# Prompt retention: moving the per-chunk state update from VectorE to TensorE accumulation with a ScalarE copy

A Trainium2 kernel in raw Bass, reviewed for correctness before it was run.

## The reference

~~~python
import jax, jax.numpy as jnp
from jax import lax
import numpy as np
D_MODEL = 1024
BATCH = 1
SEQ = 2048
DEPTH = 1
DEC_BATCH = 8
DEC_SEQ = 1
PAST_LEN = 16384
PAGE_SIZE = 128
HEAD_DIM = 128
RET_HEADS = 4
RET_W = RET_HEADS * HEAD_DIM
MLA_HEADS = 4
MLA_NOPE = 128
MLA_ROPE = 64
MLA_V = 128
MLA_W = MLA_HEADS * MLA_V
Q_LORA = 384
KV_LORA = 256
MEM_HEADS = 4
MEM_W = MEM_HEADS * HEAD_DIM
N_MEM = 256
D_MIX = RET_W + MLA_W + MEM_W
RET_CHUNK = 128
Q_BLOCK = 128
ROPE_BASE = 10000.0
EPS = 1e-6
MLA_SCALE = (MLA_NOPE + MLA_ROPE) ** -0.5
MEM_SCALE = HEAD_DIM ** -0.5
IN_SIZES = (RET_W, RET_W, RET_W, Q_LORA, KV_LORA, MLA_ROPE, MEM_W, D_MIX)
D_IN = RET_W * 3 + Q_LORA + KV_LORA + MLA_ROPE + MEM_W + D_MIX
kernel_name = 'hybrid_retention_mla_memory_step'
def _split_cols(z, sizes):
    out, o = [], 0
    for s in sizes:
        out.append(z[..., o:o + s])
        o += s
    return out
def rms_norm(x, g):
    xf = x.astype(jnp.float32)
    y = xf * lax.rsqrt(jnp.mean(xf * xf, axis=-1, keepdims=True) + EPS)
    return (y * g.astype(jnp.float32)).astype(x.dtype)
def rope(x, pos):
    d = x.shape[-1]
    inv = ROPE_BASE ** (-jnp.arange(0, d, 2, dtype=jnp.float32) / d)
    ang = pos.astype(jnp.float32)[:, None] * inv[None, :]
    if x.ndim == 4:
        ang = ang[:, None, :]
    c = jnp.cos(ang).astype(x.dtype)
    s = jnp.sin(ang).astype(x.dtype)
    x1, x2 = x[..., : d // 2], x[..., d // 2:]
    return jnp.concatenate([x1 * c - x2 * s, x2 * c + x1 * s], axis=-1)
def retention(q, k, v, state0):
    B, T, H, dk = q.shape
    dv = v.shape[-1]
    chunk = RET_CHUNK if T % RET_CHUNK == 0 else T
    n = T // chunk
    f32 = jnp.float32
    log_g = jnp.log1p(-jnp.exp2(-5.0 - jnp.arange(H, dtype=f32)))
    idx = jnp.arange(chunk, dtype=f32)
    diff = idx[:, None] - idx[None, :]
    intra = jnp.where(diff[None] >= 0, jnp.exp(jnp.maximum(diff, 0.0)[None] * log_g[:, None, None]), 0.0)
    q_dec = jnp.exp((idx[:, None] + 1.0) * log_g[None, :])
    k_dec = jnp.exp((chunk - 1.0 - idx)[:, None] * log_g[None, :])
    s_dec = jnp.exp(chunk * log_g)
    def to_chunks(a):
        return a.astype(f32).reshape(B, n, chunk, H, a.shape[-1]).transpose(1, 0, 2, 3, 4)
    def step(S, inp):
        qb, kb, vb = inp
        sc = jnp.einsum('bihd,bjhd->bhij', qb, kb) * intra[None]
        o = (jnp.einsum('bhij,bjhe->bihe', sc, vb)
             + jnp.einsum('bihd,bhde->bihe', qb * q_dec[None, :, :, None], S))
        S = S * s_dec[None, :, None, None] + jnp.einsum('bjhd,bjhe->bhde', kb * k_dec[None, :, :, None], vb)
        return S, o
    S, o = lax.scan(step, state0.astype(f32), (to_chunks(q), to_chunks(k), to_chunks(v)))
    o = o.transpose(1, 0, 2, 3, 4).reshape(B, T, H, dv)
    return o.astype(v.dtype), S.astype(state0.dtype)
def head_norm(o, g):
    B, T, H, dv = o.shape
    of = o.astype(jnp.float32)
    mu = jnp.mean(of, axis=-1, keepdims=True)
    var = jnp.mean((of - mu) ** 2, axis=-1, keepdims=True)
    y = ((of - mu) * lax.rsqrt(var + EPS)).reshape(B, T, H * dv)
    return (y * g.astype(jnp.float32)).astype(o.dtype)
def project(h, pos, norm_g, w_in, qnorm_g, w_uq, w_uk, kvnorm_g):
    B, T, _ = h.shape
    z = rms_norm(h, norm_g) @ w_in
    rq, rk, rv, cq, ckv, kpe, mq, gate = _split_cols(z, IN_SIZES)
    rq = rope(rq.reshape(B, T, RET_HEADS, HEAD_DIM), pos)
    rk = rope(rk.reshape(B, T, RET_HEADS, HEAD_DIM), pos) * (HEAD_DIM ** -0.5)
    rv = rv.reshape(B, T, RET_HEADS, HEAD_DIM)
    q = jnp.einsum('btc,chd->bthd', rms_norm(cq, qnorm_g), w_uq)
    q_nope = q[..., :MLA_NOPE]
    q_pe = rope(q[..., MLA_NOPE:], pos)
    q_lat = jnp.einsum('bthd,chd->bthc', q_nope, w_uk)
    ckv = rms_norm(ckv, kvnorm_g)
    kpe = rope(kpe, pos)
    mq = mq.reshape(B, T, MEM_HEADS, HEAD_DIM)
    return rq, rk, rv, q_lat, q_pe, ckv, kpe, mq, gate
def mla_prompt(q_lat, q_pe, ckv, kpe):
    B, S, H, C = q_lat.shape
    nb = S // Q_BLOCK
    qlb = q_lat.reshape(B, nb, Q_BLOCK, H, C).transpose(1, 0, 2, 3, 4)
    qpb = q_pe.reshape(B, nb, Q_BLOCK, H, MLA_ROPE).transpose(1, 0, 2, 3, 4)
    kpos = jnp.arange(S)
    def blk(args):
        ql, qp, i = args
        s = jnp.einsum('bqhc,bkc->bhqk', ql, ckv) + jnp.einsum('bqhr,bkr->bhqk', qp, kpe)
        qpos = i * Q_BLOCK + jnp.arange(Q_BLOCK)
        s = jnp.where(kpos[None, :] <= qpos[:, None], s.astype(jnp.float32) * MLA_SCALE, -jnp.inf)
        p = jax.nn.softmax(s, axis=-1).astype(ckv.dtype)
        return jnp.einsum('bhqk,bkc->bqhc', p, ckv)
    o = lax.map(blk, (qlb, qpb, jnp.arange(nb)))
    return o.transpose(1, 0, 2, 3, 4).reshape(B, S, H, C)
def mla_sample(q_lat, q_pe, ckv_new, kpe_new, pool_ckv, pool_kpe, page_table):
    DB, T, H, C = q_lat.shape
    ckv_past = pool_ckv[page_table].reshape(DB, -1, KV_LORA)
    kpe_past = pool_kpe[page_table].reshape(DB, -1, MLA_ROPE)
    P = ckv_past.shape[1]
    s_past = jnp.einsum('bqhc,bkc->bhqk', q_lat, ckv_past) + jnp.einsum('bqhr,bkr->bhqk', q_pe, kpe_past)
    s_new = jnp.einsum('bqhc,bkc->bhqk', q_lat, ckv_new) + jnp.einsum('bqhr,bkr->bhqk', q_pe, kpe_new)
    causal = jnp.tril(jnp.ones((T, T), dtype=bool))
    s_new = jnp.where(causal, s_new.astype(jnp.float32) * MLA_SCALE, -jnp.inf)
    s = jnp.concatenate([s_past.astype(jnp.float32) * MLA_SCALE, s_new], axis=-1)
    p = jax.nn.softmax(s, axis=-1).astype(ckv_new.dtype)
    return (jnp.einsum('bhqk,bkc->bqhc', p[..., :P], ckv_past)
            + jnp.einsum('bhqk,bkc->bqhc', p[..., P:], ckv_new))
def mem_kv(mem, mem_norm_g, w_mem_kv):
    B, M, _ = mem.shape
    kv = rms_norm(mem, mem_norm_g) @ w_mem_kv
    k = kv[..., :MEM_W].reshape(B, M, MEM_HEADS, HEAD_DIM)
    v = kv[..., MEM_W:].reshape(B, M, MEM_HEADS, HEAD_DIM)
    return k, v
def mem_attend(q, mk, mv):
    B, T = q.shape[:2]
    s = jnp.einsum('bthd,bmhd->bhtm', q, mk).astype(jnp.float32) * MEM_SCALE
    p = jax.nn.softmax(s, axis=-1).astype(mv.dtype)
    return jnp.einsum('bhtm,bmhd->bthd', p, mv).reshape(B, T, MEM_W)
def merge(h, ret_o, mla_lat, mem_o, gate, ret_gn_g, w_uv, w_out):
    B, T, _ = h.shape
    ret = head_norm(ret_o, ret_gn_g)
    mla = jnp.einsum('bthc,chd->bthd', mla_lat, w_uv).reshape(B, T, MLA_W)
    cat = jnp.concatenate([ret, mla, mem_o], axis=-1) * jax.nn.silu(gate)
    return h + cat @ w_out
def setup_inputs(seed: int = 0) -> dict:
    key = jax.random.key(seed)
    ks = jax.random.split(key, 24)
    f32 = jnp.float32
    N_PAGES = PAST_LEN // PAGE_SIZE
    n_used = DEC_BATCH * N_PAGES
    N_PHYS = n_used + n_used // 4
    nrm = lambda k, shape, scale: jax.random.normal(k, shape, f32) * scale
    gain = lambda k, shape: 1.0 + 0.02 * jax.random.normal(k, shape, f32)
    perm = jax.random.permutation(ks[6], N_PHYS)
    page_table = perm[:n_used].reshape(DEC_BATCH, N_PAGES).astype(jnp.int32)
    return {
        'x_prompt': nrm(ks[0], (BATCH, SEQ, D_MODEL), 1.0),
        'x_sample': nrm(ks[1], (DEC_BATCH, DEC_SEQ, D_MODEL), 1.0),
        'mem_prompt': nrm(ks[2], (BATCH, N_MEM, D_MODEL), 1.0),
        'cache_ckv': nrm(ks[3], (DEPTH, N_PHYS, PAGE_SIZE, KV_LORA), 1.0),
        'cache_kpe': nrm(ks[4], (DEPTH, N_PHYS, PAGE_SIZE, MLA_ROPE), 1.0),
        'page_table': page_table,
        'state_ret': nrm(ks[5], (DEPTH, DEC_BATCH, RET_HEADS, HEAD_DIM, HEAD_DIM), 0.1),
        'cache_mem_k': nrm(ks[7], (DEPTH, DEC_BATCH, N_MEM, MEM_HEADS, HEAD_DIM), 1.0),
        'cache_mem_v': nrm(ks[8], (DEPTH, DEC_BATCH, N_MEM, MEM_HEADS, HEAD_DIM), 1.0),
        'norm_g': gain(ks[9], (DEPTH, D_MODEL)),
        'w_in': nrm(ks[10], (DEPTH, D_MODEL, D_IN), D_MODEL ** -0.5),
        'ret_gn_g': gain(ks[11], (DEPTH, RET_W)),
        'mla_qnorm_g': gain(ks[12], (DEPTH, Q_LORA)),
        'w_uq': nrm(ks[13], (DEPTH, Q_LORA, MLA_HEADS, MLA_NOPE + MLA_ROPE), Q_LORA ** -0.5),
        'w_uk': nrm(ks[14], (DEPTH, KV_LORA, MLA_HEADS, MLA_NOPE), KV_LORA ** -0.5),
        'mla_kvnorm_g': gain(ks[15], (DEPTH, KV_LORA)),
        'w_uv': nrm(ks[16], (DEPTH, KV_LORA, MLA_HEADS, MLA_V), KV_LORA ** -0.5),
        'mem_norm_g': gain(ks[17], (DEPTH, D_MODEL)),
        'w_mem_kv': nrm(ks[18], (DEPTH, D_MODEL, 2 * MEM_W), D_MODEL ** -0.5),
        'w_out': nrm(ks[19], (DEPTH, D_MIX, D_MODEL), D_MIX ** -0.5),
        'final_norm_g': gain(ks[20], (D_MODEL,)),
    }
def reference(x_prompt, x_sample, mem_prompt, cache_ckv, cache_kpe, page_table, state_ret, cache_mem_k, cache_mem_v,
              norm_g, w_in, ret_gn_g, mla_qnorm_g, w_uq, w_uk, mla_kvnorm_g, w_uv, mem_norm_g, w_mem_kv, w_out,
              final_norm_g):
    T_p = x_prompt.shape[1]
    T_s = x_sample.shape[1]
    pos_p = jnp.arange(T_p, dtype=jnp.int32)
    pos_s = PAST_LEN + jnp.arange(T_s, dtype=jnp.int32)
    hp, hs = x_prompt, x_sample
    ckv_p_l, kpe_p_l, ret_p_l, mk_p_l, mv_p_l = [], [], [], [], []
    ckv_s_l, kpe_s_l, ret_s_l = [], [], []
    for l in range(DEPTH):
        rq, rk, rv, q_lat, q_pe, ckv, kpe, mq, gate = project(
            hp, pos_p, norm_g[l], w_in[l], mla_qnorm_g[l], w_uq[l], w_uk[l], mla_kvnorm_g[l])
        state0 = jnp.zeros((hp.shape[0], RET_HEADS, HEAD_DIM, HEAD_DIM), dtype=hp.dtype)
        ret_o, ret_state = retention(rq, rk, rv, state0)
        mla_lat = mla_prompt(q_lat, q_pe, ckv, kpe)
        mk, mv = mem_kv(mem_prompt, mem_norm_g[l], w_mem_kv[l])
        mem_o = mem_attend(mq, mk, mv)
        hp = merge(hp, ret_o, mla_lat, mem_o, gate, ret_gn_g[l], w_uv[l], w_out[l])
        ckv_p_l.append(ckv); kpe_p_l.append(kpe); ret_p_l.append(ret_state); mk_p_l.append(mk); mv_p_l.append(mv)
        rq, rk, rv, q_lat, q_pe, ckv, kpe, mq, gate = project(
            hs, pos_s, norm_g[l], w_in[l], mla_qnorm_g[l], w_uq[l], w_uk[l], mla_kvnorm_g[l])
        ret_o, ret_state = retention(rq, rk, rv, state_ret[l])
        mla_lat = mla_sample(q_lat, q_pe, ckv, kpe, cache_ckv[l], cache_kpe[l], page_table)
        mem_o = mem_attend(mq, cache_mem_k[l], cache_mem_v[l])
        hs = merge(hs, ret_o, mla_lat, mem_o, gate, ret_gn_g[l], w_uv[l], w_out[l])
        ckv_s_l.append(ckv); kpe_s_l.append(kpe); ret_s_l.append(ret_state)
    y_prompt = rms_norm(hp, final_norm_g)
    y_sample = rms_norm(hs, final_norm_g)
    return (y_prompt, y_sample,
            jnp.stack(ckv_p_l), jnp.stack(kpe_p_l), jnp.stack(ret_p_l), jnp.stack(mk_p_l), jnp.stack(mv_p_l),
            jnp.stack(ckv_s_l), jnp.stack(kpe_s_l), jnp.stack(ret_s_l))
_drawn_inputs = setup_inputs
def setup_inputs(seed=0):
    import zlib
    import numpy as np
    out = dict(_drawn_inputs(seed))
    spreads = {}
    factors = {'cache_ckv': 8.0,
     'cache_kpe': 8.0,
     'ret_gn_g': 71.991,
     'mla_qnorm_g': 8.0,
     'mla_kvnorm_g': 8.994,
     'mem_norm_g': 23.714,
     'final_norm_g': 25.174,
     'cache_mem_k': 7.934,
     'cache_mem_v': 6.682}
    for name, (base, spread) in spreads.items():
        noise = np.random.default_rng([zlib.crc32(name.encode()), seed]).standard_normal(out[name].shape)
        drawn = base * np.exp(spread * noise) if base else spread * noise
        out[name] = __import__('jax').numpy.asarray(drawn.astype(out[name].dtype))
    for name, factor in factors.items():
        out[name] = (out[name] * factor).astype(out[name].dtype)
    return out
~~~

## The kernel before

This version passed the check below.

Parts that the change does not touch are left out, as marked.

~~~python
from contextlib import ExitStack
import numpy as np
import concourse.bass as bass
from concourse import mybir
F32 = mybir.dt.float32
F32R = mybir.dt.float32r
I32 = mybir.dt.int32
ALU = mybir.AluOpType
ACT = mybir.ActivationFunctionType
AX_X = mybir.AxisListType.X
RMAX = bass.bass_isa.ReduceOp.max
P = 128
D = 1024
SEQ = 2048
DEC = 8
PAST = 16384
PAGE = 128
HEADS = 4
HD = 128
ROPE = 64
QL = 384
KVL = 256
NMEM = 256
MIX = 3 * HEADS * HD
W3 = HEADS * HD
NAT = 3 * W3 + QL + KVL + ROPE
TRN = W3 + MIX
D_IN = NAT + TRN
KD = D // P
BLOCKS = SEQ // P
EPS = 1e-6
MLA_SCALE = float((HD + ROPE) ** -0.5)
MEM_SCALE = float(HD ** -0.5)
O_RQ, O_RK, O_RV, O_CQ, O_CKV, O_KPE, O_MQ, O_GATE = 0, 512, 1024, 1536, 1920, 2176, 2240, 2752
# ... lines 35 to 40 left out
class Room:
# ... lines 42 to 44 left out
    def sb(self, name, shape, dt=F32):
        return self.ctx.enter_context(self.nc.sbuf_tensor(f"{self.tag}_{name}", shape, dt))
    def ps(self, name, shape, dt=F32):
        return self.ctx.enter_context(self.nc.psum_tensor(f"{self.tag}_{name}", shape, dt))
    def sem(self, name):
        self.sems.append(self.nc.alloc_semaphore(f"{self.tag}_{name}"))
# ... lines 51 to 73 left out
SW = 2 * P
QUAD = 4
STRIPES = ([("N", O_CQ + c, min(SW, O_MQ - O_CQ - c)) for c in range(0, O_MQ - O_CQ, SW)]
# ... lines 77 to 79 left out
LATE = next(s for s, q in enumerate(STRIPES) if q[0] == "T1")
GATES = next(s for s, q in enumerate(STRIPES) if q[0] == "T0")
SLOTS = 4 * (len(STRIPES) - LATE)
HALF_SEQ = SEQ // 2
MEM_STRIPES = 2 * W3 // SW
MEM_TILES = 2 * MEM_STRIPES
KEY_TILES = HEADS // 2
EARLY = MEM_TILES + KEY_TILES
HALF = KD // 2
PAIRS = 2 + BLOCKS // 2
SAMPLE = 2 + BLOCKS
ROWS_AT = (11, 14)
# ... lines 92 to 115 left out
def project(nc, t, hold):
    with ExitStack() as ctx:
        r = Room(nc, ctx, "pj")
        with ExitStack() as front_half:
            raw = front_half.enter_context(nc.sbuf_tensor("pj_raw", [P, 2, KD, SW], F32, side="right"))
            xh, xl = [[front_half.enter_context(nc.sbuf_tensor(f"pj_{n}0", [P, KD, HALF_SEQ], F32R, side="right")),
# ... lines 122 to 131 left out
            with ExitStack() as early:
                def first(name, shape, dt=F32):
                    return early.enter_context(nc.sbuf_tensor(f"pn_{name}", shape, dt))
# ... lines 135 to 145 left out
            with ExitStack() as middle:
                def turning(name, shape):
                    return middle.enter_context(nc.sbuf_tensor(f"pj_{name}", shape, F32))
# ... lines 149 to 173 left out
        TURNS = 2 * SAMPLE + 1
# ... lines 175 to 201 left out
        with nc.Block() as block:
            @block.gpsimd
            def _(pool):
                def root_of(q):
# ... lines 206 to 211 left out
                    pool.wait_ge(mean_ok, q + 2)
                    pool.tensor_tensor(root, mean, half[0:w, 0:n], ALU.pow).then_inc(root_ok, 1)
                pool.memset(half[:, :], -0.5).then_inc(mean_ok, 1)
                for m in range(MEM_STRIPES):
# ... lines 216 to 411 left out
            def _(dve):
                def scale(q, u):
                    w = of_pair(q)[0]
                    of = mem_gain if q == 0 else gain[:, :]
                    if u == 0:
                        if q < 2:
                            dve.wait_ge(gain_in if q else mem_gain_in, 16)
                        dve.wait_ge(root_ok, q + 1)
                    at = x[0:w, (2 * q + u) % 4, :]
                    dve.scalar_tensor_tensor(at, at, stat[0:w, q % 2, 1, u:u + 1], of[0:w, :], ALU.mult, ALU.mult).then_inc(xn_ok, 1)
# ... lines 422 to 515 left out
            def _(pe):
# ... lines 517 to 569 left out
                def sample_rows(s, u):
# ... lines 571 to 582 left out
                    if u == rows_at(s)[1]:
                        pe.wait_ge(row4_ok, s + 1)
                        if s >= 1:
                            pe.wait_ge(row_ok, s)
                        pe.matmul(ps_row[0:DEC, 0:w], parts[:, :], rows4[:, 0:w], start=True, stop=True).then_inc(row_ps, 1)
                pe.wait_ge(consts, 16)
                turn(0)
# ... lines 590 to 625 left out
BATCHES = BLOCKS // BATCH4
WIDE = BATCH4 * P
STAGES = 7
BANKS = 8
TURNS_OF = ("ckv0", "ckv1", "kp", "cq0", "cq1", "cq2")
PRODUCTS = tuple(f"{k}{n}" for k in "kvq" for n in range(HEADS)) + ("pe0", "pe0s", "pe1", "pe1s")
TURN_AFTER = 10
LAST_PRODUCTS = [k for k in PRODUCTS if k[0] in "kv"] + [k for k in PRODUCTS if k[0] == "p"] + [k for k in PRODUCTS if k[0] == "q"]
# ... lines 634 to 671 left out
class Begin:
    def __init__(self, nc, ctx, early):
        def sb(to, name, shape, dt=F32R):
            return to.enter_context(nc.sbuf_tensor(f"begin_{name}", shape, dt))
# ... lines 676 to 679 left out
        self.arrived, self.second = [nc.alloc_semaphore(f"begin_{n}") for n in ("arrived", "second")]
        self.st_out = [nc.alloc_semaphore(f"begin_st_out{j}") for j in range(STAGES)]
        self.landed = []
        self.sems = [self.arrived, self.second] + self.st_out
    def take(self, nc, early):
        self.keys1, self.query1, self.q_rot1, self.value0, self.value1 = [
            early.enter_context(nc.sbuf_tensor(f"begin_{n}", [P, 2, WIDE], F32R)) for n in ("keys1", "query1", "q_rot1", "value0", "value1")]
def prompt_latent_prepare(nc, t, begin, early):
    with ExitStack() as ctx:
        r = Room(nc, ctx, "lp")
        with ExitStack() as latents:
            zc = latents.enter_context(nc.sbuf_tensor("lp_zc", [P, 2, BATCH4, QL + KVL + ROPE], F32))
# ... lines 692 to 738 left out
        with nc.Block() as block:
# ... lines 740 to 977 left out
            def _(pe):
                THREE = ((0, 0), (1, 0), (0, 1))
# ... lines 980 to 1036 left out
CHUNK = 4
AHEAD = 2
ROWS = AHEAD + 1
RING = 4
PAIR = 2 * P
PAIRS_Q = BLOCKS // 2
class Ahead:
    def __init__(self, nc, ctx):
        def sb(name, shape, dt=F32R):
            return ctx.enter_context(nc.sbuf_tensor(f"ahead_{name}", shape, dt))
# ... lines 1047 to 1050 left out
        self.w_in = [nc.alloc_semaphore(f"ahead_w_in{c}") for c in range(3)]
        self.gate_in, self.cat_in, self.w_hi, self.w_ok, self.silu_ok, self.gated_ok, self.hi_ok, self.lo_ok = [
            nc.alloc_semaphore(f"ahead_{n}") for n in "gate_in cat_in w_hi w_ok silu_ok gated_ok hi_ok lo_ok".split()]
        self.cat_out = [nc.alloc_semaphore(f"ahead_cat_out{j}") for j in range(2)]
        self.sems = self.w_in + self.cat_out + [self.gate_in, self.cat_in, self.w_hi, self.w_ok, self.silu_ok, self.gated_ok, self.hi_ok, self.lo_ok]
JC = MIX // P
AHEAD_COLS = 5 * 2 * D + 4 * MIX
def prompt_latent_attention(nc, t, begin, early, last):
    with ExitStack() as ctx:
        r = Room(nc, ctx, "la")
        r.sems.extend(begin.sems)
        def of_head(name, b, j):
            return (early if b == 0 else ctx).enter_context(nc.sbuf_tensor(f"la_{name}{b}_{j}", [P, 2, WIDE], F32R))
# ... lines 1064 to 1137 left out
        LAST = (HEADS - 1) * PAIRS_Q
        w_rows = t["w_out"].rearrange("a (j p) n -> p (a j) n", p=P)
        gate0 = ahead.gate[:, :, :]
        U = len(units)
        W_HIGH = [(U - 5, 0), (U - 5, 2), (U - 4, 0), (U - 4, 2)]
        W_LOW = [(U - 5, 2), (U - 4, 0), (U - 4, 2), (U - 4, 4)]
        SILU = [(U - 3, 4), (U - 2, 0), (U - 2, 2)]
        GATED = [(U - 2, 0), (U - 2, 2), (U - 2, 4)]
        CAT_HIGH = [(U - 2, 4), (U - 2, 6), (U - 1, 0)]
        CAT_LOW = [(U - 2, 6), (U - 1, 0), (U - 1, 2)]
# ... lines 1148 to 1151 left out
        with nc.Block() as block:
# ... lines 1153 to 1189 left out
            def _(dve):
# ... lines 1191 to 1201 left out
                def bias(u, q):
                    s, n = u % ROWS, len(chunks(u, q))
                    dve.wait_ge(s_ok, first_chunk[u][q] + n)
                    link(dve.reduce_max(soft[:, s, q, 0:1], chunk_max[:, s, q, 0:n], AX_X))
                    dve.tensor_scalar(soft[:, s, q, 1:2], soft[:, s, q, 0:1], -MLA_SCALE, None, ALU.mult).then_inc(bias_ok, 1)
                def normalise(u, q):
                    s = u % ROWS
                    n = (2 * units[u][1] + q + 1) * P
                    dve.wait_ge(exp_ok, 2 * u + q + 1)
                    link(dve.reciprocal(soft[:, s, q, 3:4], soft[:, s, q, 2:3]))
                    dve.tensor_scalar(row[:, s, q, 0:n], row[:, s, q, 0:n], soft[:, s, q, 3:4], None, ALU.mult).then_inc(row_ok, 1)
# ... lines 1213 to 1246 left out
            def _(act):
                def exp(u, q):
                    s = u % ROWS
                    n = (2 * units[u][1] + q + 1) * P
                    act.wait_ge(bias_ok, 2 * u + q + 1)
                    act.activation(row[:, s, q, 0:n], row[:, s, q, 0:n], ACT.Exp, bias=soft[:, s, q, 1:2], scale=MLA_SCALE,
                                   accum_out=soft[:, s, q, 2:3]).then_inc(exp_ok, 1)
                def high_part(u, g):
                    n = first_group[u] + g
# ... lines 1256 to 1284 left out
            def _(pe):
                arrived = set()
                def score(u, q, n):
# ... lines 1288 to 1312 left out
                    pe.matmul(out, xr[:, 0, block], xp[:, of], start=False, stop=False)
                    pe.matmul(out, xr[:, 1, block], xp[:, of], start=False, stop=True).then_inc(s_ps, 1)
                def turn(u, g):
                    h, p = units[u]
# ... lines 1317 to 1362 left out
def merge(nc, t, ahead, ident, h):
    with ExitStack() as ctx:
# ... lines 1365 to 1403 left out
        SAMPLE_AT = {4: (0, 1), 6: (2,), 8: (3,), 10: (4,), JC: (5,)}
        with nc.Block() as block:
# ... lines 1406 to 1458 left out
            def _(dve):
                for m in (gated_ok, lo_ok, h_ok, y_ok):
                    m.start(dve)
                STEPS = 2 + 11
# ... lines 1463 to 1546 left out
            def _(pe):
# ... lines 1548 to 1553 left out
                def sample(pair):
# ... lines 1555 to 1563 left out
                    mm.then_inc(s_mm, 1)
                def body(b, i, j, first=False):
                    pe.wait_ge(lo_ok.sem, lo_ok.of(b))
                    pe.wait_ge(h_ok.sem, h_ok.of(b, 2))
# ... lines 1568 to 1580 left out
                    if first:
                        for pair in SAMPLE_AT[JC]:
                            sample(pair)
                body(0, 0, 0, first=True)
                body(1, 0, 1)
                pe.wait_ge(s_rows_ok, 1)
                pe.wait_ge(consts, 48)
                for n in range(2):
                    mm = pe.matmul(ps_f[:, n * 512:(n + 1) * 512], parts[:, n, :], s_rows, start=True, stop=True)
                mm.then_inc(s_ps, 1)
                with pe.Fori(0, BLOCKS // 2 - 1) as i:
                    for j in range(2):
                        body(i * 2 + j + 2, i + 1, j)
GP = 16
TPP = PAGE * GP // P
STEPS = DEC * PAST // (PAGE * GP)
SUB = P // GP
VW = KVL + 2
QUADS = 4
TQ = TPP // QUADS
QR = P // QUADS
SETS = DEC // QUADS
PER_SET = STEPS // SETS
PAGES_SEEN = GP // QUADS
CH = (KVL + ROPE) // QR
ROWS_Q = QUADS * HEADS
DEEP = 4
STRIDE = STEPS // BLOCKS
PIECES = ((0, 4), (4, 8), (8, 10))
# ... lines 1610 to 1615 left out
def sample_attention_and_retention(nc, t, keep):
    with ExitStack() as ctx:
# ... lines 1618 to 1643 left out
        ps_o = r.ps("ps_o", [P, 512])
        (late_in, acc_clear, acc_in, chain, t_ok, s_ps, low_ok, exp_ok,
         p_ps, p_ok, pv_ps, acc_ok, fin_dve, fin_pe, fin_act, out) = [
            r.sem(n) for n in ("late_in acc_clear acc_in chain t_ok s_ps low_ok exp_ok "
                               "p_ps p_ok pv_ps acc_ok fin_dve fin_pe fin_act out").split()]
        nat_in = [r.sem(f"nat_in{k}") for k in range(DEEP)]
        nat_in[1] = keep.rows1_in
        m = Room(nc, ctx, "rm")
        z = m.sb("z", [P, 2, 3 * W3])
        mq = m.sb("mq", [P, 2, HEADS, P])
        mkT, mask = keep.mkT, keep.mask
        mv = m.sb("mv", [P, 2, W3])
        gain = m.sb("gain", [P, HEADS])
        qT = m.sb("qT", [P, HEADS, P])
        kT = m.sb("kT", [P, HEADS, P])
        scT = m.sb("scT", [P, HEADS, P])
        state = m.sb("state", [P, HEADS, HD])
        stats = m.sb("stats", [P, HEADS, 6])
        mean_var = m.sb("mean_var", [P, HEADS, 2])
        var = m.sb("var", [P, HEADS])
        root = m.sb("root", [P, HEADS])
        half = m.sb("half", [P, HEADS])
        negative = m.sb("negative", [P, HEADS])
        shift = m.sb("shift", [P, HEADS])
        normed = m.sb("normed", [P, HEADS, HD])
        bias = m.sb("bias", [P, HEADS])
        m_total = m.sb("total", [P, HEADS])
        m_inv = m.sb("inv", [P, HEADS])
        m_probs = m.sb("probs", [P, HEADS, NMEM])
        probsT = m.sb("probsT", [P, HEADS, 2, P])
        cat_r = m.sb("cat_r", [P, HEADS, P])
        cat_m = m.sb("cat_m", [P, HEADS, P])
        bank_a = m.ps("bank_a", [P, HEADS, P])
        bank_b = m.ps("bank_b", [P, HEADS, P])
        bank_m = m.ps("bank_m", [P, HEADS, NMEM])
        bank_c = bank_m[:, 0:2, :].rearrange("p a (c q) -> p (a c) q", c=2)
        (mv_in, state_clear, qT_ps, kT_ps, mem_ps, st_ps, sc_ps, out_ps, pT_ps, pv_ps_m, rT_ps, qT_ok, kT_ok,
         bias_ok, exp_ok_m, scT_ok, inv_ok, pn_ok, state_ok, var_ok, power_ok, root_ok, pT_ok, cat_m_ok, normed_ok, cat_r_ok,
         state_out) = [
            m.sem(n) for n in ("mv_in state_clear qT_ps kT_ps mem_ps st_ps sc_ps out_ps pT_ps pv_ps rT_ps qT_ok kT_ok "
                               "bias_ok exp_ok scT_ok inv_ok pn_ok state_ok var_ok power_ok root_ok pT_ok cat_m_ok normed_ok cat_r_ok "
                               "state_out").split()]
        z_in = [m.sem(f"z_in{j}") for j in range(2)]
        gain_in = m.sem("gain_in")
        cat_r_out, cat_m_out = m.sem("cat_r_out"), m.sem("cat_m_out")
        S_DEC = [float(np.float32((1.0 - 2.0 ** (-5.0 - h)) ** P)) for h in range(HEADS)]
        def begun(g, after):
            b, rest = divmod(g - 1 - after, STRIDE)
            return b if rest == 0 and 0 <= b < BLOCKS else None
        with nc.Block() as block:
            @block.sync
            def _(sp):
                def load(b):
                    if b >= 2:
                        sp.wait_ge(out_ps, b - 1)
                        sp.wait_ge(st_ps, b - 1)
                        sp.wait_ge(mem_ps, b - 1)
                        sp.wait_ge(qT_ps, b - 1)
# ... lines 1702 to 1705 left out
                def store(b):
                    sp.wait_ge(cat_m_ok, b + 1)
                    sp.dma_start(t["s_cat"][b, :, 2 * W3:], cat_m[:, :, :].rearrange("p h q -> p (h q)")).then_inc(cat_m_out, 16)
                    sp.wait_ge(cat_r_ok, b + 1)
                    sp.dma_start(t["s_cat"][b, :, 0:W3], cat_r[:, :, :].rearrange("p h q -> p (h q)")).then_inc(cat_r_out, 16)
                load(0)
# ... lines 1712 to 1717 left out
                for to, of in ((fold[:, :, :].rearrange("p u n -> p (u n)"), t["c_fold"]),
                               (w_uv[:, :, :], t["w_uv"].rearrange("a (c p) h d -> p (a c) (h d)", p=P))):
                    sp.dma_start(to, of).then_inc(late_in, 16)
                sp.dma_start(gain[:, :], t["ret_gn_g"].rearrange("a (h d) -> d (a h)", d=HD), allow_slow_non_contiguous=True)\
                  .then_inc(gain_in, 16)
                for b in range(BLOCKS):
                    if b + 2 < BLOCKS:
                        load(b + 2)
                    store(b)
                sp.wait_ge(state_ok, BLOCKS)
                sp.dma_start(t["new_ret_p"].rearrange("a b h d e -> d (a b h) e"), state[:, :, :]).then_inc(state_out, 16)
                sp.wait_ge(state_out, 16)
                sp.wait_ge(cat_m_out, 16 * BLOCKS)
# ... lines 1731 to 1735 left out
            def _(pool):
                def head_roots(b):
                    pool.wait_ge(power_ok, 1 + 2 * b)
                    pool.wait_ge(var_ok, b + 1)
                    if b >= 1:
                        pool.wait_ge(normed_ok, b)
                    pool.tensor_tensor(root[:, :], var[:, :], half[:, :], ALU.pow).then_inc(power_ok, 1)
                    pool.tensor_scalar(negative[:, :], mean_var[:, :, 0], -1.0, 1.0, ALU.mult, ALU.mult).then_inc(power_ok, 1)
                    pool.wait_ge(power_ok, 2 * b + 3)
                    pool.tensor_tensor(shift[:, :], negative[:, :], root[:, :], ALU.mult).then_inc(root_ok, 1)
                pool.memset(half[:, :], -0.5).then_inc(power_ok, 1)
                pool.memset(state[:, :, :], 0.0).then_inc(state_clear, 1)
                for g in range(1, STEPS + DEEP):
                    if g == 3:
# ... lines 1750 to 1757 left out
            def _(dve):
# ... lines 1759 to 1780 left out
                def add_up(g):
                    u, s = g // PER_SET, g % 2
                    dve.wait_ge(exp_ok, g + 1)
                    if g == 0:
                        dve.wait_ge(acc_in, 16 * QUADS)
# ... lines 1786 to 1792 left out
                def memory_top(b):
                    dve.wait_ge(mem_ps, b + 1)
                    if b >= 1:
                        dve.wait_ge(exp_ok_m, b)
                    dve.tensor_reduce(bias[:, :], bank_m[:, :, :], AX_X, ALU.min).then_inc(bias_ok, 1)
                def mask_scores(b):
                    dve.wait_ge(sc_ps, b + 1)
                    dve.tensor_tensor(scT[:, :, :], bank_a[:, :, :], mask[:, :, :], ALU.mult).then_inc(scT_ok, 1)
                def invert_total(b):
                    dve.wait_ge(exp_ok_m, b + 1)
                    if b >= 1:
                        dve.wait_ge(pn_ok, b)
                    dve.reciprocal(m_inv[:, :], m_total[:, :]).then_inc(inv_ok, 1)
                def new_state(b):
                    dve.wait_ge(out_ps, b + 1)
                    dve.wait_ge(st_ps, b + 1)
                    for h in range(HEADS):
                        last = dve.scalar_tensor_tensor(state[:, h, :], state[:, h, :], S_DEC[h], bank_b[:, h, :], ALU.mult, ALU.add)
                    last.then_inc(state_ok, 1)
                def head_statistics(b):
                    if b >= 1:
                        dve.wait_ge(root_ok, b)
                    for h in range(HEADS):
                        last = dve.bn_stats(stats[:, h, :], bank_c[:, h, :])
                    link(last)
                    for h in range(HEADS):
                        last = dve.bn_aggr(mean_var[:, h, :], stats[:, h, :])
                    link(last)
                    dve.tensor_scalar(var[:, :], mean_var[:, :, 1], EPS, None, ALU.add).then_inc(var_ok, 1)
                for g in range(STEPS + 2):
                    if g < STEPS:
                        turn(g, 0)
                    if g == 0:
                        dve.memset(acc[:, :, :].rearrange("p b n -> p (b n)"), 0.0).then_inc(acc_clear, 1)
                        dve.memset(ps_o[:, :], 0.0)
                        dve.memset(none[:, :], 0.0)
                    if 1 <= g <= STEPS:
                        new_low(g - 1)
                    if begun(g, 2) is not None:
                        invert_total(begun(g, 2))
                    if g < STEPS:
                        turn(g, 1)
                    if g >= 2:
                        add_up(g - 2)
                    if begun(g, 1) is not None:
                        memory_top(begun(g, 1))
                    if begun(g, 2) is not None:
                        mask_scores(begun(g, 2))
                    if begun(g, 3) is not None:
                        new_state(begun(g, 3))
                        head_statistics(begun(g, 3))
                    if g < STEPS:
                        turn(g, 2)
                dve.wait_ge(acc_ok, STEPS)
                dve.tensor_copy(last_low[:, :], low[:, 0, :]).then_inc(fin_dve, 1)
                dve.wait_ge(fin_pe, 1)
                lowT = ps_s[0:SETS, 0, 0:P]
                link(dve.tensor_reduce(lowest[:, :], lowT.rearrange("u (j n) -> u n j", j=QUADS), AX_X, ALU.min))
                dve.tensor_tensor(below[:, :, :], lowest[:, :].unsqueeze(1).to_broadcast([SETS, QUADS, QR]),
                                  lowT.rearrange("u (j n) -> u j n", j=QUADS), ALU.subtract).then_inc(fin_dve, 1)
                dve.wait_ge(fin_pe, 2)
                link(dve.tensor_copy(weight[:, :], ps_s[:, 1, 0:SETS]))
# ... lines 1855 to 1865 left out
            def _(act):
                def exp(g):
# ... lines 1868 to 1873 left out
                    act.activation(probs[:, s, :], ps_s[:, s, 0:TQ * QR], ACT.Exp, bias=low[:, 1 - s, u:u + 1], scale=1.0,
                                   accum_out=total[:, s:s + 1]).then_inc(exp_ok, 1)
                def copy_probs(g):
                    s = g % 2
# ... lines 1878 to 1882 left out
                def queries(b):
                    act.wait_ge(qT_ps, b + 1)
                    if b >= 1:
                        act.wait_ge(out_ps, b)
                    act.copy(qT[:, :, :], bank_a[:, :, :]).then_inc(qT_ok, 1)
                def keys(b):
                    act.wait_ge(kT_ps, b + 1)
                    if b >= 1:
                        act.wait_ge(sc_ps, b)
                    act.copy(kT[:, :, :], bank_b[:, :, :]).then_inc(kT_ok, 1)
                def memory_exp(b):
                    act.wait_ge(bias_ok, b + 1)
                    if b >= 1:
                        act.wait_ge(pT_ps, 2 * b)
                        act.wait_ge(inv_ok, b)
                    for h in range(HEADS):
                        last = act.activation(m_probs[:, h, :], bank_m[:, h, :], ACT.Exp, bias=bias[:, h:h + 1], scale=-1.0,
                                              accum_out=m_total[:, h:h + 1])
                    last.then_inc(exp_ok_m, 1)
                def memory_share(b):
                    act.wait_ge(inv_ok, b + 1)
                    act.wait_ge(exp_ok_m, b + 1)
                    for h in range(HEADS):
                        last = act.activation(m_probs[:, h, :], m_probs[:, h, :], ACT.Copy, scale=m_inv[:, h:h + 1])
                    last.then_inc(pn_ok, 1)
                def memory_turned(b, n):
                    act.wait_ge(pT_ps, 2 * b + n + 1)
                    if b >= 1:
                        act.wait_ge(pv_ps_m, b)
                    act.copy(probsT[:, 2 * n:2 * n + 2, :, :].rearrange("p h m q -> p (h m q)"),
                             bank_m[:, 2:4, :].rearrange("p h m -> p (h m)")).then_inc(pT_ok, 1)
                def memory_out(b):
                    act.wait_ge(pv_ps_m, b + 1)
                    if b >= 1:
                        act.wait_ge(cat_m_out, 16 * b)
                    act.copy(cat_m[:, :, :], bank_a[:, :, :]).then_inc(cat_m_ok, 1)
                def normalise(b):
                    act.wait_ge(root_ok, b + 1)
                    if b >= 1:
                        act.wait_ge(rT_ps, b)
                    for h in range(HEADS):
                        last = act.activation(normed[:, h, :], bank_c[:, h, :], ACT.Identity, bias=shift[:, h:h + 1],
                                              scale=root[:, h:h + 1])
                    last.then_inc(normed_ok, 1)
                def retention_out(b):
                    act.wait_ge(rT_ps, b + 1)
                    if b == 0:
                        act.wait_ge(gain_in, 16)
                    if b >= 1:
                        act.wait_ge(cat_r_out, 16 * b)
                    for h in range(HEADS):
                        last = act.activation(cat_r[:, h, :], bank_b[:, h, :], ACT.Copy, scale=gain[:, h:h + 1])
                    last.then_inc(cat_r_ok, 1)
                for g in range(STEPS + 2):
                    if 1 <= g <= STEPS:
                        exp(g - 1)
                    if begun(g, 1) is not None:
                        queries(begun(g, 1))
                        keys(begun(g, 1))
                    if begun(g, 2) is not None:
                        memory_share(begun(g, 2))
                    if begun(g, 3) is not None:
                        memory_turned(begun(g, 3), 0)
                    if begun(g, 4) is not None:
                        memory_out(begun(g, 4))
                        retention_out(begun(g, 4))
                    if 1 <= g <= STEPS:
                        copy_probs(g - 1)
                    if begun(g, 1) is not None:
                        memory_exp(begun(g, 1))
                    if begun(g, 3) is not None:
                        memory_turned(begun(g, 3), 1)
                        normalise(begun(g, 3))
                act.wait_ge(fin_dve, 2)
                act.activation(share[:, :, :], below[:, :, :], ACT.Exp, scale=1.0).then_inc(fin_act, 1)
            @block.tensor
            def _(pe):
                def scores(g, n):
# ... lines 1961 to 1963 left out
                    if n == 0 and g >= 2:
                        pe.wait_ge(exp_ok, g - 1)
                    for c in range(a, z):
                        for j in range(QUADS):
# ... lines 1968 to 1972 left out
                def pull_probs(g):
                    s = g % 2
                    pe.wait_ge(exp_ok, g + 1)
                    if g >= 1:
                        pe.wait_ge(p_ok, g)
                    for x in range(TQ):
                        for i in range(QUADS):
                            mm = pe.matmul(ps_p[i * QR:(i + 1) * QR, x * QUADS * ROWS_Q:(x + 1) * QUADS * ROWS_Q],
                                           probs[:, s, x * QR:(x + 1) * QR], pull[:, i, :], start=True, stop=True)
                    mm.then_inc(p_ps, 1)
                def values(g):
# ... lines 1984 to 1992 left out
                def turn_queries_keys(b):
                    pe.wait_ge(z_in[b % 2], (b // 2 + 1) * 32)
                    if b >= 1:
                        pe.wait_ge(cat_m_ok, b)
                        pe.wait_ge(cat_r_ok, b)
                    for h in range(HEADS):
                        mm = pe.transpose(bank_a[:, h, :], z[:, b % 2, h * HD:(h + 1) * HD], ident[:, :])
                    mm.then_inc(qT_ps, 1)
                    for h in range(HEADS):
                        mm = pe.transpose(bank_b[:, h, :], z[:, b % 2, W3 + h * HD:W3 + (h + 1) * HD], ident[:, :])
                    mm.then_inc(kT_ps, 1)
                def memory_scores(b):
                    pe.wait_ge(z_in[b % 2], (b // 2 + 1) * 32)
                    if b >= 1:
                        pe.wait_ge(pT_ok, 2 * b)
                        pe.wait_ge(normed_ok, b)
                    for h in range(HEADS):
                        mm = pe.matmul(bank_m[:, h, :], mq[:, b % 2, h, :], mkT[:, h, :], start=True, stop=True)
                    mm.then_inc(mem_ps, 1)
                def add_to_state(b):
                    pe.wait_ge(kT_ok, b + 1)
                    for h in range(HEADS):
                        mm = pe.matmul(bank_b[:, h, :], z[:, b % 2, W3 + h * HD:W3 + (h + 1) * HD], z[:, b % 2, 2 * W3 + h * HD:2 * W3 + (h + 1) * HD],
                                       start=True, stop=True)
                    mm.then_inc(st_ps, 1)
                def retention_scores(b):
                    pe.wait_ge(qT_ok, b + 1)
                    for h in range(HEADS):
                        mm = pe.matmul(bank_a[:, h, :], kT[:, h, :], qT[:, h, :], start=True, stop=True)
                    mm.then_inc(sc_ps, 1)
                def retention_values(b):
                    pe.wait_ge(scT_ok, b + 1)
                    pe.wait_ge(exp_ok_m, b + 1)
                    if b == 0:
                        pe.wait_ge(state_clear, 1)
                    else:
                        pe.wait_ge(state_ok, b)
                    for h in range(HEADS):
                        pe.matmul(bank_c[:, h, :], scT[:, h, :], z[:, b % 2, 2 * W3 + h * HD:2 * W3 + (h + 1) * HD],
                                  start=True, stop=False)
                        mm = pe.matmul(bank_c[:, h, :], qT[:, h, :], state[:, h, :], start=False, stop=True)
                    mm.then_inc(out_ps, 1)
                def turn_memory(b, n):
                    pe.wait_ge(pn_ok, b + 1)
                    if n == 1:
                        pe.wait_ge(pT_ok, 2 * b + 1)
                    halves = bank_m[:, 2:4, :].rearrange("p h (m q) -> p h m q", m=2)
                    for h in range(2):
# ... lines 2041 to 2043 left out
                def memory_values(b):
                    if b == 0:
                        pe.wait_ge(mv_in, 16)
                    pe.wait_ge(pT_ok, 2 * b + 2)
                    for h in range(HEADS):
                        for n in range(2):
# ... lines 2050 to 2052 left out
                def turn_retention(b):
                    pe.wait_ge(normed_ok, b + 1)
                    pe.wait_ge(state_ok, b + 1)
                    for h in range(HEADS):
                        mm = pe.transpose(bank_b[:, h, :], normed[:, h, :], ident[:, :])
                    mm.then_inc(rT_ps, 1)
                for g in range(STEPS + 2):
# ... lines 2060 to 2106 left out
MT = NMEM // P
ROWS_Z = 32
class Keep:
    def __init__(self, nc, ctx):
        def sb(name, shape, dt=F32):
            return ctx.enter_context(nc.sbuf_tensor(f"keep_{name}", shape, dt, side="right"))
# ... lines 2113 to 2123 left out
        self.rows_in = nc.alloc_semaphore("keep_rows_in")
        self.rows1_in = nc.alloc_semaphore("keep_rows1_in")
class SamplePrepare:
    def __init__(self, nc, t, ctx, r, keep, rows4, out_rows, banks, turned_over, banks_free, rows_out, gates_out, weights_split):
        def sb(name, shape, dt=F32):
            return ctx.enter_context(nc.sbuf_tensor(f"sp_{name}", shape, dt, side="right"))
# ... lines 2130 to 2133 left out
        self.w_uq = weights[:, :].rearrange("p (c n) -> p c n", c=3)
        self.state = weights[:, 0:HALF * W3].rearrange("p (b h e) -> p b h e", b=HALF, h=HEADS)
        ring = sb("ring", [P, 2 * MT * W3])
        self.mem = [of[:, j * MT * W3:(j + 1) * MT * W3].rearrange("p (m n) -> p m n", m=MT) for of in (ring, weights) for j in range(2)]
# ... lines 2138 to 2304 left out
    def pool(self, j, pool):
        t, keep = self.t, self.keep
        def store_state(i):
            pool.wait_ge(self.st_ok, HALF * (i + 1))
            pool.dma_start(t["new_ret_s"].rearrange("a b h d e -> d (a b h) e")[:, HALF * HEADS * i:HALF * HEADS * (i + 1), :],
                           self.state.rearrange("p b h e -> p (b h) e")).then_inc(self.ret_out, 16)
        W = HEADS * DEC
        if j == 0:
# ... lines 2313 to 2343 left out
    def vector(self, k, dve):
        keep, stat, W = self.keep, self.stat, HEADS * DEC
        A, B, C, D_, E, F = self.banks
# ... lines 2347 to 2349 left out
        def rotate(x, h, d, c, s, out_view):
# ... lines 2351 to 2357 left out
            return dve.tensor_tensor(out_view, self.cos[:, 0:h, 0:d], self.sin[:, 0:h, 0:d], ALU.add)
        def new_state(b):
            dve.wait_ge(self.faded_ok, b // HALF + 1)
            dve.wait_ge(self.rq_ok, 1)
# ... lines 2362 to 2442 left out
        if k == 12:
            soft = self.soft
            dve.wait_ge(self.smT_ps, 1)
            link(dve.reduce_max(soft[:, 0:1], C[0:W, 0:NMEM], AX_X))
            dve.tensor_scalar(soft[:, 1:2], soft[:, 0:1], -MEM_SCALE, None, ALU.mult).then_inc(self.bias_ok, 1)
            dve.wait_ge(self.exp_ok, 1)
            link(dve.reciprocal(soft[:, 3:4], soft[:, 2:3]))
            dve.tensor_scalar(self.pm, self.pm, soft[:, 3:4], None, ALU.mult).then_inc(self.pm_ok, 1)
# ... lines 2451 to 2458 left out
    def scalar(self, k, act):
        keep, W = self.keep, HEADS * DEC
        A, B, C, D_, E, F = self.banks
# ... lines 2462 to 2498 left out
        if k == 12:
            act.wait_ge(self.bias_ok, 1)
            act.activation(self.pm, C[0:W, 0:NMEM], ACT.Exp, bias=self.soft[:, 1:2], scale=MEM_SCALE,
                           accum_out=self.soft[:, 2:3]).then_inc(self.exp_ok, 1)
        if k == 13:
            act.wait_ge(self.pmT_ps, 1)
# ... lines 2505 to 2526 left out
    def tensor(self, k, pe):
        ident, W = self.keep.ident, HEADS * DEC
        A, B, C, D_, E, F = self.banks
# ... lines 2530 to 2580 left out
        if k == 3:
# ... lines 2582 to 2589 left out
            pe.wait_ge(self.pages_ok, 2)
            pe.matmul(E[:, P:P + STEPS], self.steps[:, :], self.pagesT[:, :], start=True, stop=True).then_inc(self.index_ps, 1)
        if k == 4:
            pe.wait_ge(self.qnT_ok, 1)
# ... lines 2594 to 2638 left out
def shape_tables():
# ... lines 2640 to 2657 left out
    tables = {
        "c_ident": np.eye(P),
        "c_rotT": np.stack([np.tile(turned[:, 0:ROPE].T, (2, 1)), np.tile(turned[:, ROPE:].T, (2, 1))], axis=1),
# ... lines 2661 to 2676 left out
INPUTS = ("x_prompt", "x_sample", "mem_prompt", "cache_ckv", "cache_kpe", "page_table", "state_ret", "cache_mem_k",
          "cache_mem_v", "norm_g", "w_in", "ret_gn_g", "mla_qnorm_g", "w_uq", "w_uk", "mla_kvnorm_g", "w_uv",
          "mem_norm_g", "w_mem_kv", "w_out", "final_norm_g")
OUTPUTS = (("y_prompt", (1, SEQ, D)), ("y_sample", (DEC, 1, D)), ("new_ckv_p", (1, 1, SEQ, KVL)),
# ... lines 2681 to 2683 left out
PARTS = (("s_k", (HEADS, P, 2, SEQ)), ("s_qn", (HEADS, P, 2, SEQ)), ("s_v", (HEADS, P, 2, SEQ)), ("s_qp", (HEADS * ROPE, 2, SEQ)),
         ("s_kp", (P, SEQ)))
SCRATCH = (("s_mkT", (P, HEADS * NMEM)), ("s_zn", (SEQ, NAT)), ("s_zt", (TRN, SEQ)),
           ("s_zs", (DEC, D_IN)), ("s_cat", (BLOCKS, P, MIX)), ("s_cats", (P, MIX // P * DEC)),
           ("s_acc", (1, DEC * VW)))
def build(nc, arrays):
    t = {name: nc.dram_tensor(name, shape, dt, kind="ExternalInput").ap() for name, (shape, dt) in arrays.items()}
    t.update((name, nc.dram_tensor(name, shape, F32, kind="ExternalOutput").ap()) for name, shape in OUTPUTS)
    t.update((name, nc.dram_tensor(name, shape, F32, kind="Internal").ap()) for name, shape in SCRATCH + PARTS)
# ... lines 2693 to 2710 left out
~~~

## The change

The decayed retention state is now formed in PSUM instead of by VectorE. A diagonal matrix `fade`, holding `S_DEC[h]` per head, is built once, and `add_to_state` accumulates `fade.T @ state` on top of the key-value product in `bank_b`. ScalarE then copies the finished state back to SBUF in one instruction. This takes four `scalar_tensor_tensor` operations per chunk off the busy VectorE queue.

~~~diff
--- before.py
+++ after.py
@@ -1657,8 +1657,9 @@
         qT = m.sb("qT", [P, HEADS, P])
         kT = m.sb("kT", [P, HEADS, P])
         scT = m.sb("scT", [P, HEADS, P])
         state = m.sb("state", [P, HEADS, HD])
+        fade = m.sb("fade", [P, HEADS, P])
         stats = m.sb("stats", [P, HEADS, 6])
         mean_var = m.sb("mean_var", [P, HEADS, 2])
         var = m.sb("var", [P, HEADS])
         root = m.sb("root", [P, HEADS])
@@ -1677,12 +1678,12 @@
         bank_b = m.ps("bank_b", [P, HEADS, P])
         bank_m = m.ps("bank_m", [P, HEADS, NMEM])
         bank_c = bank_m[:, 0:2, :].rearrange("p a (c q) -> p (a c) q", c=2)
         (mv_in, state_clear, qT_ps, kT_ps, mem_ps, st_ps, sc_ps, out_ps, pT_ps, pv_ps_m, rT_ps, qT_ok, kT_ok,
-         bias_ok, exp_ok_m, scT_ok, inv_ok, pn_ok, state_ok, var_ok, power_ok, root_ok, pT_ok, cat_m_ok, normed_ok, cat_r_ok,
+         fade_ok, bias_ok, exp_ok_m, scT_ok, inv_ok, pn_ok, state_ok, var_ok, power_ok, root_ok, pT_ok, cat_m_ok, normed_ok, cat_r_ok,
          state_out) = [
             m.sem(n) for n in ("mv_in state_clear qT_ps kT_ps mem_ps st_ps sc_ps out_ps pT_ps pv_ps rT_ps qT_ok kT_ok "
-                               "bias_ok exp_ok scT_ok inv_ok pn_ok state_ok var_ok power_ok root_ok pT_ok cat_m_ok normed_ok cat_r_ok "
+                               "fade_ok bias_ok exp_ok scT_ok inv_ok pn_ok state_ok var_ok power_ok root_ok pT_ok cat_m_ok normed_ok cat_r_ok "
                                "state_out").split()]
         z_in = [m.sem(f"z_in{j}") for j in range(2)]
         gain_in = m.sem("gain_in")
         cat_r_out, cat_m_out = m.sem("cat_r_out"), m.sem("cat_m_out")
@@ -1802,17 +1803,12 @@
                     dve.wait_ge(exp_ok_m, b + 1)
                     if b >= 1:
                         dve.wait_ge(pn_ok, b)
                     dve.reciprocal(m_inv[:, :], m_total[:, :]).then_inc(inv_ok, 1)
-                def new_state(b):
-                    dve.wait_ge(out_ps, b + 1)
-                    dve.wait_ge(st_ps, b + 1)
-                    for h in range(HEADS):
-                        last = dve.scalar_tensor_tensor(state[:, h, :], state[:, h, :], S_DEC[h], bank_b[:, h, :], ALU.mult, ALU.add)
-                    last.then_inc(state_ok, 1)
                 def head_statistics(b):
                     if b >= 1:
                         dve.wait_ge(root_ok, b)
+                    dve.wait_ge(out_ps, b + 1)
                     for h in range(HEADS):
                         last = dve.bn_stats(stats[:, h, :], bank_c[:, h, :])
                     link(last)
                     for h in range(HEADS):
@@ -1825,8 +1821,11 @@
                     if g == 0:
                         dve.memset(acc[:, :, :].rearrange("p b n -> p (b n)"), 0.0).then_inc(acc_clear, 1)
                         dve.memset(ps_o[:, :], 0.0)
                         dve.memset(none[:, :], 0.0)
+                        for h in range(HEADS):
+                            last = dve.tensor_scalar(fade[:, h, :], ident[:, :], S_DEC[h], None, ALU.mult)
+                        last.then_inc(fade_ok, 1)
                     if 1 <= g <= STEPS:
                         new_low(g - 1)
                     if begun(g, 2) is not None:
                         invert_total(begun(g, 2))
@@ -1838,9 +1837,8 @@
                         memory_top(begun(g, 1))
                     if begun(g, 2) is not None:
                         mask_scores(begun(g, 2))
                     if begun(g, 3) is not None:
-                        new_state(begun(g, 3))
                         head_statistics(begun(g, 3))
                     if g < STEPS:
                         turn(g, 2)
                 dve.wait_ge(acc_ok, STEPS)
@@ -1915,8 +1913,12 @@
                     act.wait_ge(pv_ps_m, b + 1)
                     if b >= 1:
                         act.wait_ge(cat_m_out, 16 * b)
                     act.copy(cat_m[:, :, :], bank_a[:, :, :]).then_inc(cat_m_ok, 1)
+                def new_state(b):
+                    act.wait_ge(out_ps, b + 1)
+                    act.wait_ge(st_ps, b + 1)
+                    act.copy(state[:, :, :], bank_b[:, :, :]).then_inc(state_ok, 1)
                 def normalise(b):
                     act.wait_ge(root_ok, b + 1)
                     if b >= 1:
                         act.wait_ge(rT_ps, b)
@@ -1941,8 +1943,9 @@
                         keys(begun(g, 1))
                     if begun(g, 2) is not None:
                         memory_share(begun(g, 2))
                     if begun(g, 3) is not None:
+                        new_state(begun(g, 3))
                         memory_turned(begun(g, 3), 0)
                     if begun(g, 4) is not None:
                         memory_out(begun(g, 4))
                         retention_out(begun(g, 4))
@@ -2010,11 +2013,16 @@
                         mm = pe.matmul(bank_m[:, h, :], mq[:, b % 2, h, :], mkT[:, h, :], start=True, stop=True)
                     mm.then_inc(mem_ps, 1)
                 def add_to_state(b):
                     pe.wait_ge(kT_ok, b + 1)
+                    if b == 0:
+                        pe.wait_ge(fade_ok, 1)
+                    else:
+                        pe.wait_ge(state_ok, b)
                     for h in range(HEADS):
-                        mm = pe.matmul(bank_b[:, h, :], z[:, b % 2, W3 + h * HD:W3 + (h + 1) * HD], z[:, b % 2, 2 * W3 + h * HD:2 * W3 + (h + 1) * HD],
-                                       start=True, stop=True)
+                        pe.matmul(bank_b[:, h, :], z[:, b % 2, W3 + h * HD:W3 + (h + 1) * HD], z[:, b % 2, 2 * W3 + h * HD:2 * W3 + (h + 1) * HD],
+                                  start=True, stop=False)
+                        mm = pe.matmul(bank_b[:, h, :], fade[:, h, :], state[:, h, :], start=False, stop=True)
                     mm.then_inc(st_ps, 1)
                 def retention_scores(b):
                     pe.wait_ge(qT_ok, b + 1)
                     for h in range(HEADS):
~~~

## The check

The check is the build for the chip, then a run in the instruction-level simulator with its race detector on. The run must end, and the outputs must be finite and agree with the reference within bounds. The ways it can end:

A. it passes
B. a data race: two accesses to the same memory (SBUF, PSUM or DRAM) that nothing orders, a PSUM bank conflict among them
C. a semaphore race: a wait that different increments can meet, or an increment or clear that is not ordered with a wait and can change what the wait sees
D. deadlock or hang: instructions wait on each other for ever, whether the build finds the cycle, the simulator stops, or the run times out
E. NaN or inf turns up in an output or on the way
F. wrong values: finite, but they differ from the reference by more than the check allows
G. a read of memory that was never written or still holds another tile's data, or an access out of bounds
H. the build refuses the kernel: no space, an operand or instruction that the hardware rules do not allow, or a check of the builder such as low-precision accumulation
I. the chip stops the program with an error

## The review, before the run

**State buffer, first chunk: least trust.** `pool.memset(state[:, :, :], 0.0).then_inc(state_clear, 1)` is the first write of `state`. The only visible wait on `state_clear` is in `retention_values`, at `b == 0`.

Before the change, `add_to_state` did not read `state`. VectorE read it only after `out_ps`, which follows that wait. Now `add_to_state(0)` reads it as a matmul operand, and its waits are `kT_ok >= 1` and `fade_ok >= 1`.

- `kT_ok` comes from ScalarE's `keys(0)`, which follows a TensorE transpose of the DMA-loaded `z`.
- `fade_ok` comes from VectorE, after `turn(0, 0)`, three memsets and the four scalings of `ident`.
- Neither chain contains the completion of GpSimd's memset.

The PE loop body is not shown. However, the definitions, the semaphore list (`mem_ps st_ps sc_ps out_ps`) and the data flow all put `add_to_state(b)` before `retention_values(b)`. The later `state_clear` wait therefore cannot cover it.

The remaining rescue is indirect: PE waits on a gather that GpSimd issues after the memset. Issuing a DMA later on a queue does not prove that an earlier engine instruction completed. The kernel itself waits on `power_ok` between dependent GpSimd operations. In time the memset runs early, so the values are probably zero, but the ordering is missing.

**State, later chunks.** `add_to_state(b)` waits `state_ok >= b`, and ScalarE increments it once per chunk. `new_state(b)` waits `out_ps` and `st_ps` at `b + 1`, so both PE readers finish before the overwrite. The final store waits `state_ok >= 16`. Safe.

**bank_b.** The transpose of k is read out before `kT_ok`. The accumulation ends at `st_ps`, ScalarE copies, and `turn_retention` waits `state_ok >= b + 1`. The next transposes wait `cat_r_ok`. Safe.

**PSUM bits.** The four heads fill one 2 KiB bank. Each `start=True` clears the bank's bits, but each head's second matmul follows its first directly, before the next head starts. No open group loses its partial sum. This matches the Trainium skill's PSUM page on accumulation groups sharing a bank.

**bank_c.** `head_statistics` lost the `out_ps` wait it inherited from `new_state`, and the change adds `dve.wait_ge(out_ps, b + 1)`. `bank_c` is the first bank of `bank_m` and memory turns use the second, so there is no collision. `scT` reuse is still covered, because VectorE passes `out_ps` before the next `mask_scores`.

**fade.** It is written once at `g == 0`. The single increment is on the last of four in-order operations, and PE waits for it. Its source `ident` appears to be `keep.ident`, loaded in an earlier block.

**Semaphores.** `fade_ok` sits at the same position in the tuple and in the name string. Increment counts are 1 for `fade_ok` and 16 for `state_ok`.

**Deadlock.** STEPS is 64 and STRIDE is 4, so `begun(g, 3)` is `b` at `g = 4b + 4`. ScalarE now waits for `out_ps` before `copy_probs(g - 1)`. It already waited there for `pT_ps`. `scT_ok` comes one VectorE step earlier. No cycle is visible, though the hidden loop leaves a little doubt.

**Numerics and layout.** `fade` is symmetric, so its transpose is harmless. The product is `S_DEC[h] * state` in fp32, added to the same key-value product. Shapes are all 128 by 128.

**Space.** `fade` costs 2 KiB per partition. The hidden allocations prevent a full sum.

Chances: A 29%, B 56%, C 1%, D 4%, E 1%, F 2%, G 2%, H 4%, I 1%.

Forecast: B

## The result

The version failed with a data race.

~~~text
RaceCondition: Single-core race (core 0)
READ(rm_state) without proper synchronization with prior op WRITE(rm_state) which is Pool instruction #71, but this READ is only synchronized with Pool instructions through #69.
Prior Instruction I-9037 :  PL Memset out=[dt.float32@rm_state_set:[[512, 128], [1, 512]]] mode=Const constant=0  update:S[rm_state_clear]++1
Current Instruction I-12153 :  PE Matmult out=[dt.float32@rm_bank_b_set:[[512, 128], [1, 128]]] in=[dt.float32@rm_state_set:[[512, 128], [1, 128]], dt.float32@rm_fade_set:[[512, 128], [1, 128]]] start_tensor_calc=False stop_tensor_calc=True tile_size=(128, 128) tile_position=(0, 0) 
~~~

## The repair

A later version passed the same check. Against the failing version:

~~~diff
--- before.py
+++ after.py
@@ -2010,18 +2010,19 @@
                         pe.wait_ge(pT_ok, 2 * b)
                         pe.wait_ge(normed_ok, b)
                     for h in range(HEADS):
                         mm = pe.matmul(bank_m[:, h, :], mq[:, b % 2, h, :], mkT[:, h, :], start=True, stop=True)
                     mm.then_inc(mem_ps, 1)
                 def add_to_state(b):
                     pe.wait_ge(kT_ok, b + 1)
                     if b == 0:
                         pe.wait_ge(fade_ok, 1)
+                        pe.wait_ge(state_clear, 1)
                     else:
                         pe.wait_ge(state_ok, b)
                     for h in range(HEADS):
                         pe.matmul(bank_b[:, h, :], z[:, b % 2, W3 + h * HD:W3 + (h + 1) * HD], z[:, b % 2, 2 * W3 + h * HD:2 * W3 + (h + 1) * HD],
                                   start=True, stop=False)
                         mm = pe.matmul(bank_b[:, h, :], fade[:, h, :], state[:, h, :], start=False, stop=True)
                     mm.then_inc(st_ps, 1)
                 def retention_scores(b):
                     pe.wait_ge(qT_ok, b + 1)
~~~

## Why

**The fault.** `state` is first written on GpSimd by `pool.memset(state[:, :, :], 0.0).then_inc(state_clear, 1)`. The change makes TensorE read it in `add_to_state`:

`mm = pe.matmul(bank_b[:, h, :], fade[:, h, :], state[:, h, :], start=False, stop=True)`

At `b == 0` the waits that `add_to_state` makes before that read are `kT_ok >= 1` and `fade_ok >= 1`.

- `kT_ok` is raised by ScalarE's `keys(0)`, which follows a TensorE transpose of loaded `z`.
- `fade_ok` is raised by VectorE on the last of four scalings of `ident`.

Neither of these two producers waits on `state_clear` in the lines printed. The one visible wait on it is in `retention_values`, also at `b == 0`.

**Why the old code was ordered.** Before the change `add_to_state` read only `z`. VectorE's `new_state` read `state`, but only after `dve.wait_ge(out_ps, b + 1)`. `out_ps` is raised at the end of `retention_values`, which had already waited for `state_clear`. The first reader was `retention_values` itself, on TensorE and behind its own `state_clear` wait. Moving the arithmetic to TensorE took the decay's read of `state` out from behind that chain and put it before `retention_values`.

**The message.** The tool names the memset of `rm_state` as Pool instruction #71 and says the read is synchronized with Pool only through #69. The reader is a TensorE matmul into `rm_bank_b` with inputs `rm_state` and `rm_fade`, start flag False and stop flag True. Only the second matmul in `add_to_state` fits.

**Which chunk.** It must be `b = 0`. For `b >= 1` the code waits `state_ok >= b`. The first `state_ok` comes from ScalarE's `new_state(0)`, which waited `out_ps >= 1`, which follows the `state_clear` wait in `retention_values(0)`. Every later read is therefore ordered after the memset.

The report also shows that, on TensorE, the `state_clear` wait in `retention_values(0)` did not come before this read. Had it done so, the read would be synchronized through #71.

**The repair.** One line does all of it, in the `b == 0` branch:

`pe.wait_ge(state_clear, 1)`

The increment is attached to the memset, so it marks that write's completion. The wait stands before both matmuls of every head. It supplies the missing edge, so this is a cure and not a way round the checker. The wait does not use the value up, so the second wait on the same count in `retention_values(0)` still passes.

The repair changes nothing else. `fade`, the accumulation flags in `bank_b`, the ScalarE copy and the `out_ps` wait moved into `head_statistics` are as in the failing version, and the later version passed with them.

**Not settled.** The report does not print which head's matmul was caught. It does not say what Pool instruction #69 is or by which wait TensorE came to be ordered after it. Nor does it show what values the matmul read.

## On a chip

Whether it could do harm on a chip is not settled here: the engines run independently, and the Trainium skill's "Trainium Architecture — The Big Picture" page calls unsynchronized concurrent access to the same memory a real hazard. If TensorE read `state` before the memset landed, old SBUF contents times `fade` would enter the first state and carry into later chunks. Nothing shown tells how likely that timing is, although the memset stands early on GpSimd and the matmul waits for a load, a transpose and two other engines.

## The review in hindsight

The review forecast B and named the buffer, the writer and the reader that the tool reported, and the chunk that follows from the waits. The deciding step was to list the producers behind `kT_ok` and `fade_ok` and conclude: "Neither chain contains the completion of GpSimd's memset." It then put `add_to_state(b)` before `retention_values(b)` from the definitions and data flow, so that "The later `state_clear` wait therefore cannot cover it." The report bears that order out for `b = 0`.

It also refused the tempting excuse that the memset runs early, keeping likely timing apart from ordering.

One weakness is the sentence "PE waits on a gather that GpSimd issues after the memset." It is stated as fact although the GpSimd loop body is among the lines left out. It did no damage, because the review argued that such a path would not prove the memset complete, and the tool's limit of #69 agrees.

## What to carry to other kernels

When work moves to another engine or earlier in a chunk, list every buffer it now reads and find the wait that orders its first read after the buffer's initial write. A guard placed at the old first reader does not protect a new reader that comes before it. Check the first trip separately: here the recurring `state_ok` wait covered every later chunk and left only `b == 0` open. A write that probably finishes early is still unordered against another engine's read until some wait, direct or through other engines, depends on its completion.
